# Two gated layers of global attention, neighbourhood attention and window pooling

A Trainium2 kernel in Tile, and a series of changes to it. Each change is traced through the code, then its result is given.

Each of two layers normalises the tokens, transposes them on PE, modulates them, and keeps the features as a high part in `hh` and a low part in `hl`, so that float32r matmuls can be summed for precision. Projections feed three branches: window pooling, neighbourhood attention in `pair_unit`, and global attention in `ga_unit`, whose eight units run a pipeline of `scores`, `values` and `finish` with the maxima of later units computed by queued `shift` steps. `store_u` writes each branch's gated result back into `hh` and `hl`, and the output projection multiplies all eight feature blocks by the split `w_out`. PSUM banks are fixed tiles, which `ps_one` and `ps_wide` hand out in turn while `ps_acc` always gives `ps_c`, and SBUF tiles rotate through tagged slots. Tile derives all semaphores from the accesses in code order, so a bank or slice taken again simply receives the newer data.

## The inputs

The reference program's inputs, by name, type and shape:

~~~text
x: float32 [1, 1024, 1024]
c: float32 [1, 1024]
ctx: float32 [1, 256, 1024]
c_ctx: float32 [1024]
norm_gain: float32 [2, 1024]
w_mod: float32 [2, 1024, 3072]
b_mod: float32 [2, 3072]
w_in: float32 [2, 1024, 2816]
att_q_gain: float32 [2, 64]
att_k_gain: float32 [2, 64]
pool_w: float32 [2, 4, 64, 64]
pool_scale: float32 [2, 256]
na_q_gain: float32 [2, 64]
na_k_gain: float32 [2, 64]
na_rpb: float32 [2, 4, 15, 31]
w_out: float32 [2, 1024, 1024]
~~~

## The kernel

This version passes the check below. Parts that the changes do not touch are left out, as marked.

~~~python
from contextlib import ExitStack
import concourse.bass as bass
import concourse.tile as tile
from concourse import mybir
from concourse._compat import with_exitstack
F32 = mybir.dt.float32
F32R = mybir.dt.float32r
BF16 = mybir.dt.bfloat16
AF = mybir.ActivationFunctionType
ALU = mybir.AluOpType
AX = mybir.AxisListType
PSUM = bass.MemoryType.PSUM
DRAM = bass.MemoryType.DRAM
P = 128
D = 1024
SEQ = 1024
CTX = 256
NT = SEQ + CTX
DEPTH = 2
KT = D // P
NTL = SEQ // P
NTT = NT // P
HD = 64
EPS = 1e-6
NEG = -1e30
PB = 7
QB = 6
GA_AHEAD = 8
C_AQ, C_AK, C_AG, C_BZ, C_NQ, C_NV, C_NG = 0, 512, 768, 1280, 1792, 2304, 2560
POOL_W = (2, 4, 8, 16)
RPB_PAD = 64
RPB_H = 15 * 31
RPB_S = 2 * RPB_PAD + DEPTH * 4 * RPB_H
def na_keys(j):
    if j < 2:
        return 0, 4, 6 - 2 * j
    if j < 6:
        return j - 2, 5, None
    return 4, 4, 14 - 2 * j
class _Env:
    pass
class _Lag:
    def __init__(self):
        self.q = []
    def later(self, k, fn):
        self.q.append((k, fn))
    def tick(self):
        due = [fn for k, fn in self.q if k <= 0]
        self.q = [(k - 1, fn) for k, fn in self.q if k > 0]
        for fn in due:
            fn()
    def flush(self):
        while self.q:
            self.tick()
# ... lines 55 to 62 left out
):
    nc = tc.nc
    PE, ACT, DVE, POOL, SP = nc.tensor, nc.scalar, nc.vector, nc.gpsimd, nc.sync
    def pool(name, bufs=1, space=None, side=None):
        kw = {}
        if space is not None:
            kw["space"] = space
        if space is not DRAM:
            kw["reuse_waits"] = "tile"
        if side is not None:
            kw["side"] = side
        return tc.tile_pool(name=name, bufs=bufs, **kw)
# ... lines 75 to 80 left out
    ps_b = [pss.tile([P, 512], F32, name=f"ps_b{i}") for i in range(3)]
    ps_c = pss.tile([P, 512], F32, name="ps_c")
# ... lines 83 to 85 left out
    def use_banks(kind):
        wide.px.close()
        wp_ = wide.px.enter_context(pool(f"psw{wide.b}_{wide.n}", 1, PSUM))
        n, w = (4, 512) if kind == "one" else (2, 1024)
        wide.t = [wp_.tile([P, w], F32, name=f"ps_w{i}") for i in range(n)]
    def ps_wide(name):
        wide.n += 1
        return wide.t[wide.n % len(wide.t)]
    ps_pair = ps_bank = ps_wide
    def ps_one(name):
        wide.b += 1
        return ps_b[wide.b % 3]
    def ps_acc(name):
        return ps_c
    def dt_(shape, name, dt=F32):
        return dram.tile(shape, dt, name=name)
# ... lines 102 to 112 left out
    ident = const.tile([P, P], F32, name="ident")
    SP.dma_start(out=ident, in_=k_ident)
    ones = const.tile([P, 64], F32, name="ones")
    DVE.memset(ones, 1.0)
    onec = const.tile([P, 1], F32, name="onec")
    DVE.memset(onec, 1.0)
    cmask = const.tile([P, 64], F32, name="cmask")
    SP.dma_start(out=cmask, in_=k_mask)
    edge = const.tile([P, 2, 16], F32, name="edge")
    gcol = const.tile([P, 4, DEPTH], F32, name="gcol")
    def load_gains():
        for i, g in enumerate((na_k_gain, att_k_gain, att_q_gain, na_q_gain)):
            for hf in range(2):
                SP.dma_start(out=gcol[hf * 64:(hf + 1) * 64, i, :], in_=g.rearrange("l d -> d l"))
        DVE.tensor_scalar(out=gcol[:, 2:4], in0=gcol[:, 2:4], scalar1=0.125, scalar2=None, op0=ALU.mult)
    hh = const.tile([P, KT, NT], F32R, name="hh")
    hl = const.tile([P, KT, NT], F32R, name="hl")
    cvec = const.tile([P, KT, 2], F32, name="cvec")
    acol = const.tile([P, DEPTH, 2, KT], F32, name="acol")
    bcol = const.tile([P, DEPTH, 2, KT], F32, name="bcol")
    nbcol = const.tile([P, DEPTH, 2, KT], F32, name="nbcol")
    def rsqrt(v, n, tag):
        t = small.tile([P, n], F32, tag=tag + "t", name="rs_t")
        y = small.tile([P, n], F32, tag=tag + "y", name="rs_y")
        a = small.tile([P, n], F32, tag=tag + "a", name="rs_a")
        ACT.activation(out=t, in_=v, func=AF.Ln)
        ACT.activation(out=y, in_=t, func=AF.Exp, scale=-0.5)
        DVE.tensor_tensor(out=a, in0=y, in1=y, op=ALU.mult)
        DVE.scalar_tensor_tensor(out=a, in0=a, scalar=-0.5, in1=v, op0=ALU.mult, op1=ALU.mult)
        DVE.scalar_tensor_tensor(out=y, in0=a, scalar=1.5, in1=y, op0=ALU.add, op1=ALU.mult)
        return y
    def sigmoid(dst, src):
        ACT.activation(out=dst, in_=src, func=AF.Exp, scale=-1.0)
        ACT.activation(out=dst, in_=dst, func=AF.Ln, bias=onec)
        ACT.activation(out=dst, in_=dst, func=AF.Exp, scale=-1.0)
    def mod_part(l, c0, wpool, wbufs):
        st = _Env()
        def step(k):
            if k == 0:
                st.b = wpool.tile([P, 256], F32, name="bmod")
# ... lines 153 to 156 left out
            t = wpool.tile([P, D], F32, name="wmod", bufs=wbufs)
# ... lines 158 to 161 left out
            if k == KT - 1:
                m = wpool.tile([P, 256], F32, name="msb")
# ... lines 164 to 168 left out
    def mod_cols(l):
        g = small.tile([P, KT], F32, tag="gcol", name="gcol")
        SP.dma_start(out=g, in_=norm_gain[l].rearrange("(k p) -> p k", p=P))
        for v in range(2):
            SP.dma_start(out=bcol[:, l, v, :], in_=modd[l][v, 0:D].rearrange("(k p) -> p k", p=P))
            s = small.tile([P, KT], F32, tag="scol", name="scol")
            SP.dma_start(out=s, in_=modd[l][v, D:2 * D].rearrange("(k p) -> p k", p=P))
            DVE.scalar_tensor_tensor(out=acol[:, l, v, :], in0=s, scalar=1.0, in1=g, op0=ALU.add, op1=ALU.mult)
            DVE.tensor_scalar(out=nbcol[:, l, v, :], in0=bcol[:, l, v, :], scalar1=-1.0, scalar2=None, op0=ALU.mult)
    def rows3(t):
        return t.rearrange("p (k c) -> p k c", c=P)
    def h_norm(n, hp=None):
        ss = small.tile([P, 4], F32, tag="lnss", name="lnss")
        xts, outs = [], []
        def add(xt):
            o = rows3(hp.tile([P, D], F32, name="xn", bufs=4)) if hp else hl[:, :, NTL * P:(NTL + 1) * P]
            i = len(xts)
            xts.append(xt)
            outs.append(o if hp else xt)
            ACT.activation(out=o, in_=xt, func=AF.Square, accum_out=ss[:, i:i + 1])
        def done():
            vv = small.tile([P, 4], F32, tag="lnv", name="lnv")
            DVE.tensor_scalar(out=vv[:, :n], in0=ss[:, :n], scalar1=1.0 / D, scalar2=EPS, op0=ALU.mult, op1=ALU.add)
            y = rsqrt(vv[:, :n], n, "ln")
            for i, xt in enumerate(xts):
                DVE.tensor_scalar(out=outs[i], in0=xt, scalar1=y[:, i:i + 1], scalar2=None, op0=ALU.mult)
            return outs
        return add, done
    def h_norm_all(xts):
        add, done = h_norm(len(xts))
        for xt in xts:
            add(xt)
        return done()
    def h_steps(l, t0, xns, hp, tname="htmp"):
        n = len(xns)
        v = 0 if t0 < NTL else 1
        w = n * P
        def step(k):
            ps = ps_one("ps_ht")
            for i in range(n):
                PE.transpose(ps[:, i * P:(i + 1) * P], xns[i][:, k, :], ident)
            a, b, nb = acol[:, l, v, k:k + 1], bcol[:, l, v, k:k + 1], nbcol[:, l, v, k:k + 1]
            dst = hh[:, k, t0 * P:t0 * P + w]
            ACT.activation(out=dst, in_=ps[:, :w], func=AF.Identity, scale=a, bias=b)
            tmp = hp.tile([P, 512], F32, name=tname, bufs=2)
            POOL.tensor_scalar(out=tmp[:, :w], in0=dst.bitcast(F32), scalar1=1.0, scalar2=nb, op0=ALU.mult, op1=ALU.add)
            DVE.scalar_tensor_tensor(out=hl[:, k, t0 * P:t0 * P + w], in0=ps[:, :w], scalar=a, in1=tmp[:, :w],
                                     op0=ALU.mult, op1=ALU.subtract)
        return [lambda k=k: step(k) for k in range(KT)]
    def x_rows(t):
        return x[0, t * P:(t + 1) * P, :] if t < NTL else ctx_in[0, (t - NTL) * P:(t - NTL + 1) * P, :]
    def split_w(pair, raw, cols):
        ACT.activation(out=pair[0][:, cols], in_=raw, func=AF.Copy)
        DVE.tensor_tensor(out=pair[1][:, cols], in0=raw, in1=pair[0][:, cols].bitcast(F32), op=ALU.subtract)
    CHUNKS = ((0, 4), (4, 4), (8, 2))
# ... lines 224 to 229 left out
    todo = []
    def load_x(t0, n, tiles):
        for i, xt in enumerate(tiles):
            SP.dma_start(out=xt, in_=rows3(x_rows(t0 + i)))
        return tiles
    x0 = load_x(0, 4, [rows3(pm.tile([P, D], F32, name="xt", bufs=8)) for _ in range(4)])
    vrow = pm.tile([40, P], F32, name="vrow")
# ... lines 237 to 239 left out
    sel = pm.tile([P, 2], F32, name="sel")
    SP.dma_start(out=sel, in_=k_sel)
    def mod_load(j):
        blk = stg.tile([P, KT, 256], F32, name="wmod", bufs=4)
        for i in range(2):
            SP.dma_start(out=blk[:, :, i * P:(i + 1) * P],
                         in_=w_mod[0, :, i * D + j * P:i * D + (j + 1) * P].rearrange("(k p) c -> p k c", p=P))
        return blk
    def mod_rows(blk):
        ps = ps_acc("ps_mod")
        for k in range(KT):
            g = k % 4 * 32
            PE.matmul(ps[g:g + 32, 0:256], csel[:, k, :], blk[:, k, :], start=(k < 4), stop=(k >= 4))
        m = pm.tile([P, 256], F32, name="mrows", bufs=2)
        ACT.activation(out=m, in_=ps[:, 0:256], func=AF.Copy)
        return m
    def mod_set(j, m):
        ps = ps_one("ps_sel")
        for i in range(2):
            PE.matmul(ps[:, 2 * i:2 * i + 2], m[:, i * P:(i + 1) * P], sel, start=True, stop=True)
        DVE.tensor_scalar(out=acol[:, 0, :, j], in0=ps[:, 2:4], scalar1=vcol[:, 32 + j:33 + j], scalar2=vcol[:, 16 + j:17 + j],
                          op0=ALU.add, op1=ALU.mult)
        DVE.tensor_scalar(out=bcol[:, 0, :, j], in0=ps[:, 0:2], scalar1=vcol[:, 24 + j:25 + j], scalar2=None, op0=ALU.add)
        DVE.tensor_scalar(out=nbcol[:, 0, :, j], in0=bcol[:, 0, :, j], scalar1=-1.0, scalar2=None, op0=ALU.mult)
# ... lines 264 to 266 left out
    vcol = pm.tile([P, 40], F32, name="vcol")
    DVE.tensor_copy(vcol, ps[:, 0:40])
    DVE.tensor_scalar(out=vcol[:, 32:40], in0=vcol[:, 32:40], scalar1=1.0, scalar2=None, op0=ALU.add)
    csig = pm.tile([P, 16], F32, name="csig")
# ... lines 271 to 273 left out
    csel = pm.tile([P, KT, 32], F32, name="csel")
# ... lines 275 to 277 left out
    def emit_bias(kz):
        z = kz.tile([64, RPB_PAD], F32, name="rpbz")
        DVE.memset(z, 0.0)
        SP.dma_start(out=rpbd[:, 0:RPB_PAD], in_=z)
        SP.dma_start(out=rpbd[:, RPB_S - RPB_PAD:], in_=z)
        SP.dma_start(out=rpbd[:, RPB_PAD:RPB_S - RPB_PAD],
                     in_=na_rpb.rearrange("l h a b -> (l h a b)").unsqueeze(0).to_broadcast([64, DEPTH * 4 * RPB_H]))
    def head(src, h, kind, cols):
        return src[h // 2, kind, h % 2 * 64:(h % 2 + 1) * 64, cols]
    def load_parts(t, src, h, cols, top=0):
        for kind in range(2):
            i = kind ^ top
            SP.dma_start(out=t[i * 64:(i + 1) * 64].bitcast(F32), in_=head(src, h, kind, cols))
    for l in range(DEPTH):
# ... lines 292 to 302 left out
        def fill(n=1):
            for _ in range(n):
                if todo:
                    todo.pop(0)()
        def load_w_tile(cols, k):
            wh = wp.tile([P, 512], F32R, name="wh", bufs=9)
            wl = wp.tile([P, 512], F32R, name="wl", bufs=9)
            raw = wp.tile([P, 512], F32, name="wraw", bufs=4)
            o = 0
            for c0, w in cols:
                SP.dma_start(out=raw[:, o:o + w], in_=w_in[l, k * P:(k + 1) * P, c0:c0 + w])
                o += w
            split_w((wh, wl), raw[:, :o], slice(0, o))
            return wh, wl
        def load_w(cols):
            return [load_w_tile(cols, k) for k in range(KT)]
        def proj_tok(W, t, n, off=0):
            ps = ps_bank("ps_tok")
            ts_ = slice(t * P, (t + 1) * P)
            for k in range(KT):
                wh, wl = W[k]
                a, b = hh[:, k, ts_], hl[:, k, ts_]
                PE.matmul(ps[:, :n], a, wh[:, off:off + n], start=(k == 0), stop=False)
                PE.matmul(ps[:, :n], a, wl[:, off:off + n], start=False, stop=False)
                PE.matmul(ps[:, :n], b, wh[:, off:off + n], start=False, stop=(k == KT - 1))
            return ps
        def feat_step(ps, W, k, f, t0, n):
            wh, wl = W[k]
            fs, ts_ = slice(f * P, (f + 1) * P), slice(t0, t0 + n)
            PE.matmul(ps[:, :n], wh[:, fs], hh[:, k, ts_], start=(k == 0), stop=False)
            PE.matmul(ps[:, :n], wh[:, fs], hl[:, k, ts_], start=False, stop=False)
            PE.matmul(ps[:, :n], wl[:, fs], hh[:, k, ts_], start=False, stop=(k == KT - 1))
        def proj_feat(W, f, t0, n, bank=None):
            ps = (bank or ps_bank)("ps_feat")
            for k in range(KT):
                feat_step(ps, W, k, f, t0, n)
            return ps
        def silu_to(dst, ps, n, s=None):
            s = s or wp.tile([P, 512], F32, name="sig", bufs=2)
            sigmoid(s[:, :n], ps)
            DVE.tensor_tensor(out=dst, in0=ps, in1=s[:, :n], op=ALU.mult)
        ntok = SEQ if last else NT
        L = ntok + (24 if last else 32)
        streams = [(0, 8, SEQ)] + ([] if last else [(SEQ, 24 + SEQ, CTX)])
        def pool_mix(f):
            z = zt[:, f]
            sa = pb.tile([P, NT + 32], F32, name="sa", tag="sa")
            sb = pb.tile([P, NT + 32], F32, name="sb", tag="sb")
            pl = pb.tile([P, NT], F32, name="pl")
            cur, nxt, wid = z, sa, 1
            for g in range(2 * f + 2):
                n = L - 2 * wid + 1
                POOL.tensor_tensor(out=nxt[:, :n], in0=cur[:, :n], in1=cur[:, wid:wid + n], op=ALU.add)
                wid *= 2
                cur, nxt = nxt, (sb if nxt is sa else sa)
                if g >= 2 * f:
                    r = slice((g - 2 * f) * 64, (g - 2 * f + 1) * 64)
                    for d0, o, nn in streams:
                        lo = o - wid // 2
                        for e, i in ((0, lo), (8, lo + nn - 8)):
                            POOL.tensor_tensor(out=cur[r, i:i + 8], in0=cur[r, i:i + 8], in1=edge[r, f, e:e + 8], op=ALU.mult)
                        DVE.scalar_tensor_tensor(out=pl[r, d0:d0 + nn], in0=cur[r, lo:lo + nn], scalar=1.0 / wid,
                                                 in1=z[r, o:o + nn], op0=ALU.mult, op1=ALU.subtract)
            return pl
        def pool_out(f, pl):
            wbd = pb.tile([P, P], F32, name="wbd", bufs=2)
# ... lines 369 to 371 left out
            psc = pb.tile([P, 1], F32, name="psc", bufs=2)
# ... lines 373 to 379 left out
        def pool_in(f, t0, n, ps):
            if f < 2:
                o = t0 + (8 if t0 < SEQ else 24)
                ACT.activation(out=zt[:, f, o:o + n], in_=ps[:, :n], func=AF.Copy)
            else:
                silu_to(ub[:, f - 2, t0:t0 + n], ps[:, :n], n)
        if l:
            W = early_w + [load_w_tile([(C_BZ, 512)], k) for k in range(2, KT)]
            banks = []
            for i in range(2):
                pr = ps_pair("ps_feat")
                banks += [pr[:, 0:512], pr[:, 512:1024]]
            for i in range(2):
                for k in range(2):
# ... lines 394 to 403 left out
        else:
            W = []
            banks = [ps_bank("ps_feat") for _ in range(4)]
            rows = None
            x1 = [rows3(pm.tile([P, D], F32, name="xt", bufs=8)) for _ in range(4)]
            for j in range(KT + 4):
                if j < KT:
                    W.append(load_w_tile([(C_BZ, 512)], j))
                    if j + 1 < KT:
                        blocks.append(mod_load(j + 1))
                    if 2 <= j < 6:
                        load_x(2 + j, 1, x1[j - 2:j - 1])
                    nxt = mod_rows(blocks[j])
                if 1 <= j <= KT:
                    mod_set(j - 1, rows)
                    first_h[j - 1]()
                if j == 4:
                    add1, done1 = h_norm(4)
                if 4 <= j < 8:
                    add1(x1[j - 4])
                if j == 7:
                    todo += h_steps(0, 4, done1(), wp, "sig")
                if j == KT:
                    SP.dma_start(out=edge, in_=k_edge)
                    x2 = load_x(NTL, 2, [rows3(pm.tile([P, D], F32, name="xt", bufs=8)) for _ in range(2)])
                if j == KT + 2:
                    todo += h_steps(0, NTL, h_norm_all(x2), wp, "sig")
                rows = nxt
                if j > KT:
# ... lines 433 to 439 left out
        if l:
            av = lp.tile([P, NTT, 128], F32, name="av")
        nv = lp.tile([P, NTT, 256], F32, name="nv")
        if not l:
            av = lp.tile([P, NTT, 128], F32, name="av")
# ... lines 445 to 447 left out
        zt = pb.tile([P, 2, NT + 32], F32, name="zt")
        ub = pb.tile([P, 2, NT], F32, name="ub")
# ... lines 450 to 482 left out
        W = load_w([(C_NG, 256)])
        if l == 0:
            load_gains()
        for t in range(ntq):
            ps = proj_tok(W, t, 256)
            g = wp.tile([P, 512], F32, name="gate", bufs=2)
# ... lines 489 to 496 left out
        W = load_w([(C_AK, 256), (C_NV, 256)])
        ipx = ExitStack()
        def open_ip():
            env.ip = ipx.enter_context(pool(f"ip{l}", side=left))
            ip = env.ip
            cs, sn = [ip.tile([P, NTL, 64], F32, name=n) for n in ("cos", "sin")]
# ... lines 503 to 505 left out
            for nm, gain in (("k", att_k_gain), ("q", att_q_gain)):
                g = ip.tile([P, 64], F32, name="g" + nm)
# ... lines 508 to 510 left out
                ct = ip.tile([P, NTL, 64], F32, name="ct" + nm)
                st = ip.tile([P, NTL, 64], F32, name="st" + nm)
# ... lines 513 to 522 left out
        def qk_norm(ps, nh, t, rope):
            ip = env.ip
            w = nh * 64
            sq = ip.tile([P, 512], F32, name="sq", bufs=2)
            ACT.activation(out=sq[:, :w], in_=ps, func=AF.Square)
            ss = small.tile([P, 8], F32, tag="qss", name="qss")
            DVE.reduce_sum(out=ss[:, :nh], in_=sq[:, :w].rearrange("p (h d) -> p h d", d=64), axis=AX.X)
            v = small.tile([P, 8], F32, tag="qv", name="qv")
            DVE.tensor_scalar(out=v[:, :nh], in0=ss[:, :nh], scalar1=1.0 / HD, scalar2=EPS, op0=ALU.mult, op1=ALU.add)
            y = rsqrt(v[:, :nh], nh, "qk")
            xn = ip.tile([P, 512], F32, name="qkn", bufs=3)
# ... lines 534 to 539 left out
            r = ip.tile([P, 512], F32, name="qkr", bufs=3)
            r2 = ip.tile([P, 512], F32, name="qkr2", bufs=1)
# ... lines 542 to 553 left out
        def qk_store(xr, np_, t, gain, dst):
# ... lines 555 to 557 left out
            hi = env.ip.tile([P, 4, P], F32R, name="qkhi", bufs=3)
            lo = env.ip.tile([P, 4, P], F32R, name="qklo", bufs=3)
# ... lines 560 to 579 left out
        W = load_w([(C_AQ, 512)])
# ... lines 581 to 587 left out
        W = load_w([(C_NQ, 512)])
# ... lines 589 to 600 left out
        W = load_w([(C_AG, 512)])
        gates = []
        def gate_tok(t):
            ps = proj_tok(W, t, 512)
            g = wp.tile([P, 512], F32, name="gate", bufs=2)
            silu_to(g, ps, 512)
            SP.dma_start(out=agc[t - NTL], in_=g)
        def gate_out(ps, f, t0, n, s=None):
            g = s or wp.tile([P, 512], F32, name="gate", bufs=2)
            silu_to(g, ps, 512, s)
            SP.dma_start(out=agd[f, :, t0:t0 + n], in_=g)
        def gate_feat(f, t0, n):
            gate_out(proj_feat(W, f, t0, n, ps_one if f == 3 else None), f, t0, n)
        gates = [lambda t=t: gate_tok(t) for t in range(NTL, ntq)]
        gates += [lambda f=f, t0=t0, n=n: gate_feat(f, t0, n) for f in range(4) for t0, n in chunks[:2]]
        for g in gates[:2]:
            g()
# ... lines 618 to 622 left out
        akx, attx = ExitStack(), ExitStack()
        ak_ = akx.enter_context(pool(f"attk{l}", side=left))
        tab_bufs = [(ak_.tile([P, 14, 64], F32, name=f"ntab{i}"), ak_.tile([P, 10, 64], F32, name=f"itab{i}")) for i in range(2)]
        def kst():
            return ak_.tile([P, NT], F32R, name="kst", bufs=6)
        def load_twice(t, src, h, kind):
            for i in range(2):
                SP.dma_start(out=t[i * 64:(i + 1) * 64].bitcast(F32), in_=head(src, h, kind, slice(0, NT)))
            return t
        def load_gk(g):
            k1, k2 = load_twice(kst(), kad, g, 1), kst()
            SP.dma_start(out=k2[64:128].bitcast(F32), in_=head(kad, g, 0, slice(0, NT)))
            POOL.memset(k2[0:64].bitcast(F32), 0.0)
            POOL.memset(k2[0:1].bitcast(F32), 1.0)
            return k1, k2
        def na_table(h):
            T, I = tab_bufs[h % 2]
            for qr in range(2):
                off = RPB_PAD + (l * 4 + h) * RPB_H + (1 - qr) * 31 + 15
                SP.dma_start(out=T[qr * 64:(qr + 1) * 64],
                             in_=bass.AP(rpbd.tensor, rpbd.offset + off, [[RPB_S - 1, 64], [31, 14], [1, 64]]))
            DVE.tensor_tensor(out=T, in0=T, in1=cmask.unsqueeze(1).to_broadcast([P, 14, 64]), op=ALU.add)
        def na_inner(h):
            T, I = tab_bufs[h % 2]
            ACT.activation(out=I, in_=T[:, 2:12], func=AF.Copy)
            POOL.memset(I[0:64, 8:10], NEG)
            POOL.memset(I[64:128, 0:1], NEG)
            POOL.memset(I[64:128, 9:10], NEG)
        def load_nq(h, c0, n):
            t = ak_.tile([P, 512], F32R, name="nq", tag="q", bufs=QB)
            load_parts(t[:, :n], qnd, h, slice(c0, c0 + n))
            return t
        cur = {}
        def na_keys_load(pr):
            places = [(hh[:, 2 + hi, :], hl[:, 2 + hi, :]) if pr else (kst(), kst()) for hi in range(2)]
            cur["k", pr] = [tuple(load_twice(places[hi][i], knd, 2 * pr + hi, 1 - i) for i in range(2)) for hi in range(2)]
        def na_q(pr, cc):
            cur["q", pr, cc] = [load_nq(2 * pr + hi, cc * 512, 512 if cc < 2 else 256) for hi in range(2)]
        na_keys_load(0)
        na_q(0, 0)
        for h in range(2):
            na_table(h)
        for g in gates[2:-1]:
            g()
        def store_u(f, t0, n, u, eng=DVE):
            dst = hh[:, f, t0:t0 + n]
            ACT.activation(out=dst, in_=u, func=AF.Copy)
            eng.tensor_tensor(out=hl[:, f, t0:t0 + n], in0=u, in1=dst.bitcast(F32), op=ALU.subtract)
        def pool_u(f, t0, n):
            u = ap_.tile([P, 512], F32, name="fin", tag="fin", bufs=4)
            SP.dma_start(out=u[:, :n], in_=upd[f, :, t0:t0 + n])
            store_u(4 + f, t0, n, u[:, :n])
        def pair_unit(t, f, qs, ks, kbase, vs, k0, nk, tabs, gsrc):
# ... lines 676 to 681 left out
            def scores(hi):
                q1, q2 = qs(hi)
                k1, k2 = ks[hi]
                S = ps_pair("ps_s")
                segs = [(base, k0 * P, 512 - base), (512, k0 * P + 512 - base, 256)] if nk else []
                segs.append((768, SEQ, 256))
                for o, kc, n in segs:
                    kc -= kbase
                    PE.matmul(S[:, o:o + n], q1, k1[:, kc:kc + n], start=True, stop=False)
                    PE.matmul(S[:, o:o + n], q2, k2[:, kc:kc + n], start=False, stop=True)
                m = small.tile([P, 1], F32, tag="m2", name="m2")
                DVE.reduce_max(out=m, in_=S[:, 768:1024], axis=AX.X)
                if nk:
                    m1 = small.tile([P, 1], F32, tag="m1", name="m1")
                    DVE.tensor_tensor_reduce(out=S[:, base:768], in0=S[:, base:768], in1=tabs[hi], scale=1.0, scalar=m,
                                             op0=ALU.add, op1=ALU.max, accum_out=m1)
                    m = m1
                nm = small.tile([P, 1], F32, tag="nm", name="nm")
                DVE.tensor_scalar(out=nm, in0=m, scalar1=-1.0, scalar2=None, op0=ALU.mult)
                st.s[hi] = S, nm
            def weights(hi):
                if hi == 0:
                    st.gate = ap_.tile([P, P], F32, name="ngate", bufs=3)
                    SP.dma_start(out=st.gate, in_=gsrc)
                    st.rg = ap_.tile([P, P], F32, name="rg", bufs=3)
                S, nm = st.s[hi]
                p = ap_.tile([P, 1024], F32, name="prob", tag="prob", bufs=PB)
                sm = small.tile([P, 1], F32, tag="sm", name="sm")
                ACT.activation(out=p[:, base:1024], in_=S[:, base:1024], func=AF.Exp, bias=nm, accum_out=sm)
                r = small.tile([P, 1], F32, tag="rr", name="rr")
# ... lines 712 to 715 left out
            def transposes(hi):
                p = st.p[hi]
                blocks = [p[:, base + i * P:base + (i + 1) * P] for i in range(nt)] + ([st.rg] if hi else [])
                pt = ap_.tile([P, 1024], F32, name="probt", tag="prob", bufs=PB)
                for i0 in range(0, len(blocks), 4):
                    part = blocks[i0:i0 + 4]
                    T = ps_one("ps_t")
                    for i, b in enumerate(part):
                        PE.transpose(T[:, i * P:(i + 1) * P], b, ident)
                    o = pt[:, i0 * P:(i0 + len(part)) * P]
                    ACT.activation(out=o, in_=T[:, :len(part) * P], func=AF.Copy)
                st.pt[hi] = pt
            def values():
                o_ps = ps_acc("ps_o")
                for i, kt in enumerate(tiles):
                    for hi in range(2):
                        PE.matmul(o_ps[hi * 64:(hi + 1) * 64, 0:P], vs(hi, kt), st.pt[hi][:, i * P:(i + 1) * P],
                                  start=(i == 0), stop=(i == nt - 1))
                u = ap_.tile([P, P], F32, name="una", bufs=2)
                DVE.tensor_tensor(out=u, in0=o_ps[:, 0:P], in1=st.pt[1][:, nt * P:(nt + 1) * P], op=ALU.mult)
                store_u(f, t * P, P, u, POOL)
            return scores, weights, transposes, values
        units, before = [], {}
        for h in range(2):
            before[3 + h] = [lambda h=h: na_inner(h)]
        def early(i, fn):
            before.setdefault(max(i, 0), []).append(fn)
        order = [0, 1, 6, 7, 4, 5, 2, 3] + list(range(NTL, ntq))
# ... lines 744 to 758 left out
        if not last:
            for g in range(2):
                for pr in range(2):
                    early(len(units) - 2, lambda f=2 * g + pr: ctx_q(f))
                    units += [("c", 2 * g + pr, t) for t in range(NTL, NTT)]
        early(len(units) - 4, lambda: gk(1))
        for i, (f, (t0, n)) in enumerate([(f, c) for f in range(2) for c in chunks]):
            early(2 + 2 * i, lambda f=f, t0=t0, n=n: pool_u(f, t0, n))
        def ctx_q(f):
            cur["cq", f] = []
            for hi in range(2):
                t2 = ap_.tile([P, 2, CTX], F32R, name="cq", tag="fin", bufs=4)
                load_parts(t2[:, 0], qad, 2 * f + hi, slice(SEQ, NT))
                POOL.memset(t2[0:64, 1].bitcast(F32), 0.0)
                SP.dma_start(out=t2[64:128, 1].bitcast(F32), in_=head(qad, 2 * f + hi, 1, slice(SEQ, NT)))
                cur["cq", f].append(t2)
        def make_unit(kind, pr, t):
            if kind == "n":
                cc = t // 4
                qt = cur["q", pr, cc]
                ts_ = slice((t - 4 * cc) * P, (t - 4 * cc + 1) * P)
                if t < NTL:
                    k0, nk, tr = na_keys(t)
                    tabs = [[b.rearrange("p a k -> p (a k)") for b in tb] for tb in tab_bufs]
                    tb = [tabs[hi][1] if tr is None else tabs[hi][0][:, tr * 64:tr * 64 + nk * P] for hi in range(2)]
                else:
                    k0, nk, tb = 0, 0, None
                return pair_unit(t, 6 + pr, lambda hi: (qt[hi][:, ts_], qt[hi][:, ts_]), cur["k", pr], 0,
                                 lambda hi, kt: nv[:, kt, (2 * pr + hi) * 64:(2 * pr + hi + 1) * 64], k0, nk, tb,
                                 ngd[t, :, pr * P:(pr + 1) * P])
            f, g = pr, pr // 2
            cq = cur["cq", f]
            ts_ = slice((t - NTL) * P, (t - NTL + 1) * P)
            return pair_unit(t, f, lambda hi: (cq[hi][:, 0, ts_], cq[hi][:, 1, ts_]), [gk(g)] * 2, 0,
                             lambda hi, kt: av[:, kt, g * 64:(g + 1) * 64], 0, 0, None,
                             agc[t - NTL, :, f * P:(f + 1) * P])
        gks = {}
        def gk(g):
            if g not in gks:
                gks[g] = load_gk(g)
            return gks[g]
        def ga_unit(cc, g, pr):
            f = 2 * g + pr
            cs = slice(cc * 512, (cc + 1) * 512)
            st = _Env()
            st.q1, st.q2 = (hh[:, f, cs], hl[:, f, cs]), [None] * 2
            st.p, st.acc = {}, [None] * 2
            def load():
                for hi in range(2):
                    load_parts(st.q1[hi], qad, 2 * f + hi, cs)
            def load2():
                for hi in range(2):
                    st.q2[hi] = ak_.tile([P, 512], F32R, name="gq", tag="q", bufs=QB)
                    load_parts(st.q2[hi], qad, 2 * f + hi, cs)
            def shift(i):
                hi, j = divmod(i, 10)
                if i == 0:
                    load2()
                    st.mx = small.tile([P, 2, 4, 3], F32, tag="gmx", name="gmx")
                q1, mx = st.q1[hi], st.mx[:, hi]
                k1 = gk(g)[0]
                S = ps_one("ps_m")
# ... lines 821 to 829 left out
                if hi and j == 9:
                    st.nn = small.tile([P, 8], F32, tag="gnn", name="gnn")
                    DVE.tensor_reduce(out=st.nn, in_=st.mx.rearrange("p h q k -> p (h q) k"), op=ALU.max, axis=AX.X, negate=True)
            def shift_rows():
                T = ps_one("ps_mt")
                PE.transpose(T[0:8, 0:P], st.nn, ident)
                r = ak_.tile([8, P], F32R, name="gmr", bufs=2)
                ACT.activation(out=r, in_=T[0:8, 0:P], func=AF.Copy)
                for hi in range(2):
                    SP.dma_start(out=st.q2[hi][0:1, :].rearrange("o (i p) -> o i p", p=P).bitcast(F32),
                                 in_=r[4 * hi:4 * hi + 4, :].bitcast(F32))
            def scores(hi, kp):
                k1, k2 = gk(g)
                S = ps_pair("ps_st").rearrange("p (a b) -> p a b", a=2)
                for i in range(2):
                    kc = slice((2 * kp + i) * P, (2 * kp + i + 1) * P)
                    PE.matmul(S[:, i, :], k1[:, kc], st.q1[hi], start=True, stop=False)
                    PE.matmul(S[:, i, :], k2[:, kc], st.q2[hi], start=False, stop=True)
                p = ap_.tile([P, 2, 512], F32, name="gp", tag="prob", bufs=PB)
                ACT.activation(out=p, in_=S, func=AF.Exp)
                st.p[hi, kp] = p
                pf = p.rearrange("p a b -> p (a b)")
                if kp == 1:
                    st.acc[hi] = ap_.tile([P, 1024], F32, name="gacc", tag="prob", bufs=PB)
                    POOL.tensor_tensor(out=st.acc[hi], in0=st.p[hi, 0].rearrange("p a b -> p (a b)"), in1=pf, op=ALU.add)
                elif kp > 1:
                    eng = DVE if kp == 4 else POOL
                    eng.tensor_tensor(out=st.acc[hi], in0=st.acc[hi], in1=pf, op=ALU.add)
                if kp == 4:
                    DVE.tensor_tensor(out=st.acc[hi][:, 0:512], in0=st.acc[hi][:, 0:512], in1=st.acc[hi][:, 512:1024], op=ALU.add)
            def values(kp, i):
                if kp == 0 and i == 0:
                    st.o = ps_acc("ps_go")
                kt = 2 * kp + i
                for hi in range(2):
                    PE.matmul(st.o[hi * 64:(hi + 1) * 64, :], av[:, kt, g * 64:(g + 1) * 64], st.p[hi, kp][:, i, :],
                              start=(kt == 0), stop=(kt == NTT - 1))
                if kt == NTT - 1:
                    st.osb = ap_.tile([P, 512], F32, name="gosb", tag="fin", bufs=4)
                    ACT.activation(out=st.osb, in_=st.o, func=AF.Copy)
            def finish():
                s_ps = ps_one("ps_gs")
                for hi in range(2):
                    PE.matmul(s_ps[hi * 64:(hi + 1) * 64, :], ones, st.acc[hi][:, 0:512], start=True, stop=True)
                gt = ap_.tile([P, 512], F32, name="ggate", tag="fin", bufs=4)
                SP.dma_start(out=gt, in_=agd[f, :, cs])
                r0 = ap_.tile([P, 512], F32, name="gr0", tag="fin", bufs=4)
                ACT.activation(out=r0, in_=s_ps, func=AF.Ln)
                ACT.activation(out=r0, in_=r0, func=AF.Exp, scale=-1.0)
                t1 = ap_.tile([P, 512], F32, name="gt1", tag="fin", bufs=4)
                DVE.tensor_tensor(out=t1, in0=s_ps, in1=r0, op=ALU.mult)
                DVE.scalar_tensor_tensor(out=t1, in0=t1, scalar=-2.0, in1=r0, op0=ALU.add, op1=ALU.mult)
                POOL.tensor_tensor(out=gt, in0=gt, in1=st.osb, op=ALU.mult)
                DVE.scalar_tensor_tensor(out=t1, in0=t1, scalar=-1.0, in1=gt, op0=ALU.mult, op1=ALU.mult)
                store_u(f, cc * 512, 512, t1)
            return shift, scores, values, finish, load, shift_rows
        gunits = [ga_unit(cc, g, pr) for cc in range(2) for g in range(2) for pr in range(2)]
        shifts = []
        for i, u in enumerate(gunits):
            own = [lambda u=u, j=j: u[0](j) for j in range(20)]
            shifts += own[:2] + ([gunits[i - 1][5]] if i else []) + own[2:]
        shifts.append(gunits[-1][5])
        for i in range(2):
            early(len(units) - 12, gunits[i][4])
        use_banks("pair")
        first = make_unit(*units[0])
# ... lines 896 to 901 left out
        pre = prex.enter_context(pool(f"pre{l}", side=right))
        ap_ = attx.enter_context(pool(f"attp{l}", side=right))
        prev = [None, None]
        nun = len(units)
        n_shifts = 7 if last else 10
        n_ahead = 21 + GA_AHEAD
        def shift_step(n, least=0):
            for _ in range(n):
                if len(shifts) > least:
                    shifts.pop(0)()
        n_all = len(shifts)
        for n, u in enumerate(units + [None, None]):
# ... lines 914 to 917 left out
            for hi in range(2):
                if fns and n:
                    fns[0](hi)
                if p1:
                    p1[2](hi)
                if fns:
                    fns[1](hi)
                if hi == 0 and n >= nun - n_shifts:
                    shift_step(1, n_all - n_ahead)
            shift_step(2 if n >= nun - n_shifts else 0, n_all - n_ahead)
            if n == 1:
                gate_out(ps_gate, *last_gate, tab_bufs[0][1].rearrange("p a k -> p (a k)")[:, 0:512])
            if p2:
                p2[3]()
            prev = [fns, p1]
        shift_step(n_ahead - (n_all - len(shifts)))
        wo = [(pre.tile([P, D], F32R, name="woh0"), pre.tile([P, D], F32R, name="wol0"))]
        for i in range(2):
            raw = pre.tile([P, 512], F32, name="woraw")
            SP.dma_start(out=raw, in_=w_out[l, 0:P, i * 512:(i + 1) * 512])
            split_w(wo[0], raw, slice(i * 512, (i + 1) * 512))
        nu = len(gunits)
        for i in range(nu):
            _, scores, values, finish, _, _ = gunits[i]
            pv = gunits[i - 1] if i else None
            if i + 2 < nu:
                gunits[i + 2][4]()
            for kp in range(5):
                lagv = None
                if kp:
                    lagv = lambda h, kp=kp: values(kp - 1, h)
                elif pv:
                    lagv = lambda h: pv[2](4, h)
                scores(0, kp)
                shift_step(1)
                if lagv:
                    lagv(0)
                    lagv(1)
                shift_step(2 if kp == 4 else 1)
                scores(1, kp)
                shift_step(2)
                if kp == 2 and pv:
                    pv[3]()
        gunits[-1][2](4, 0)
        gunits[-1][2](4, 1)
        akx.close()
        lay.close()
        opx, oprx = ExitStack(), ExitStack()
        op = opx.enter_context(pool(f"op{l}", side=left))
        def wo_tiles(k):
            return op.tile([P, D], F32R, name=f"woh{k}"), op.tile([P, D], F32R, name=f"wol{k}")
        if l:
            wo += [wo_tiles(k) for k in range(1, KT)]
            raws = [op.tile([P, D], F32, name=f"woraw{i}") for i in range(3)][::-1]
        else:
            raws = [op.tile([P, D], F32, name=f"woraw{i}") for i in range(2)]
            w7 = wo_tiles(KT - 1)
            wo += [wo_tiles(k) for k in range(1, KT - 1)] + [w7]
            raws.append(op.tile([P, D], F32, name="woraw2"))
        def load_wo(k):
            raw = raws[(k - 1) % 3]
            SP.dma_start(out=raw, in_=w_out[l, k * P:(k + 1) * P, :])
            split_w(wo[k], raw, slice(0, D))
        for k in range(1, 3):
            load_wo(k)
        gunits[-1][3]()
        attx.close()
        opr = oprx.enter_context(pool(f"opr{l}", side=right))
        for k in range(3, KT):
            load_wo(k)
        gb = opr.tile([P, D], F32, name="gateb")
        y = opr.tile([P, D], F32, name="yg")
# ... lines 990 to 992 left out
            def step(k):
                oh, ol = wo[k]
                a, b = hh[:, k, ts_], hl[:, k, ts_]
                for i2 in range(2):
                    cs = slice(i2 * 512, (i2 + 1) * 512)
                    PE.matmul(ps[:, i2, :], a, oh[:, cs], start=(k == 0), stop=False)
                    PE.matmul(ps[:, i2, :], a, ol[:, cs], start=False, stop=False)
                for i2 in range(2):
                    PE.matmul(ps[:, i2, :], b, oh[:, i2 * 512:(i2 + 1) * 512], start=False, stop=(k == KT - 1))
# ... lines 1002 to 1005 left out
        for t0, n in ochunks:
# ... lines 1007 to 1010 left out
            for i in range(n):
                t = t0 + i
                ts_ = slice(t * P, (t + 1) * P)
                xt = opr.tile([P, D], F32, name="xr", bufs=4)
# ... lines 1015 to 1035 left out
                else:
                    ps, f = proj_out(t)
                    for k in range(KT):
# ... lines 1039 to 1041 left out
                        if not last and t == NTL - 1 and k == 3:
                            early_w = []
                            for j in range(2):
                                w2 = pre.tile([P, D], F32R, name=("woh0", "wol0")[j])
                                w2 = w2[:, 0:512], w2[:, 512:1024]
                                raw = pre.tile([P, 512], F32, name="woraw")
# ... lines 1048 to 1063 left out
def _constants():
# ... lines 1065 to 1079 left out
    mask = np.tile(np.where(okc, 0.0, NEG).astype(np.float32), (2, 1))
# ... lines 1081 to 1089 left out
_INS = ['x', 'c', 'ctx', 'c_ctx', 'norm_gain', 'w_mod', 'b_mod', 'w_in', 'att_q_gain', 'att_k_gain',
        'pool_w', 'pool_scale', 'na_q_gain', 'na_k_gain', 'na_rpb', 'w_out']
_OUTS = [((1, 1024, 1024), 'float32')]
def kernel(**inputs):
# ... lines 1094 to 1100 left out
    for name in _INS:
        a = _np.ascontiguousarray(inputs[name])
        arrays[f"in_{name}_dram"] = a
        args.append(nc.dram_tensor(f"in_{name}_dram", a.shape, _mybir.dt.from_np(a.dtype), kind="ExternalInput").ap())
    for name, a in _constants().items():
        arrays[f"in_{name}_dram"] = a
        args.append(nc.dram_tensor(f"in_{name}_dram", a.shape, _mybir.dt.from_np(a.dtype), kind="ExternalInput").ap())
    for i, (shape, dtype) in enumerate(_OUTS):
        dt = _mybir.dt.from_np(_np.dtype(dtype))
        args.append(nc.dram_tensor(f"out_{i}_dram", shape, dt, kind="ExternalOutput").ap())
# ... lines 1111 to 1116 left out
~~~

## The check

Each version is built for the chip and then run in the instruction-level simulator with its race detector on. The run must end, and the outputs must be finite and agree with the reference within bounds. A version can fail by a data race (a PSUM bank conflict among them), a semaphore race, a deadlock, NaN or inf, wrong values, a read of memory that it has not written, or a refusal by the build. The simulator fills memory that was never written with NaN and refuses most reads of bytes that still belong to an earlier tile. Tile gives a tile its slot at its first write; tiles of one tag take their slots in the order in which the code first writes them, while other ready work may be reordered; a deadlock over slots is found when the kernel is built.

## Change 1, to the kernel above

~~~diff
--- before.py
+++ after.py
@@ -341,6 +341,10 @@
             s = s or wp.tile([P, 512], F32, name="sig", bufs=2)
             sigmoid(s[:, :n], ps)
             DVE.tensor_tensor(out=dst, in0=ps, in1=s[:, :n], op=ALU.mult)
+        def gate_out(ps, f, t0, n, s=None):
+            g = s or wp.tile([P, 512], F32, name="gate", bufs=2)
+            silu_to(g, ps, 512, s)
+            SP.dma_start(out=agd[f, :, t0:t0 + n], in_=g)
         ntok = SEQ if last else NT
         L = ntok + (24 if last else 32)
         streams = [(0, 8, SEQ)] + ([] if last else [(SEQ, 24 + SEQ, CTX)])
@@ -404,26 +408,32 @@
         else:
             W = []
             banks = [ps_bank("ps_feat") for _ in range(4)]
+            wide.ring = ps_b[:1]
+            G = []
             rows = None
             x1 = [rows3(pm.tile([P, D], F32, name="xt", bufs=8)) for _ in range(4)]
             for j in range(KT + 4):
                 if j < KT:
                     W.append(load_w_tile([(C_BZ, 512)], j))
+                    G.append((hh[:, j, 512:768], hh[:, j, 768:1024]))
+                    raw = wp.tile([P, 512], F32, name="wraw", bufs=4)
+                    SP.dma_start(out=raw[:, 0:256], in_=w_in[l, j * P:(j + 1) * P, C_AG:C_AG + 256])
+                    split_w(G[j], raw[:, 0:256], slice(0, 256))
                     if j + 1 < KT:
                         blocks.append(mod_load(j + 1))
-                    if 2 <= j < 6:
-                        load_x(2 + j, 1, x1[j - 2:j - 1])
+                    if 3 <= j < 7:
+                        load_x(1 + j, 1, x1[j - 3:j - 2])
                     nxt = mod_rows(blocks[j])
                 if 1 <= j <= KT:
                     mod_set(j - 1, rows)
                     first_h[j - 1]()
-                if j == 4:
+                if j == 5:
                     add1, done1 = h_norm(4)
-                if 4 <= j < 8:
-                    add1(x1[j - 4])
-                if j == 7:
+                if 5 <= j < 9:
+                    add1(x1[j - 5])
+                if j == KT:
                     todo += h_steps(0, 4, done1(), wp, "sig")
-                if j == KT:
+                    wide.ring = [ps_b[0], ps_c]
                     SP.dma_start(out=edge, in_=k_edge)
                     x2 = load_x(NTL, 2, [rows3(pm.tile([P, D], F32, name="xt", bufs=8)) for _ in range(2)])
                 if j == KT + 2:
~~~

The change defines `gate_out` earlier, splits 256 gate-weight columns into `hh[:, j, 512:1024]` during the first layer's opening loop, sets `wide.ring`, and moves the loading and squaring of `x1` one iteration later. Two things are to be checked: whether every later read of `hh` columns 512 to 1023 as token features finds what `h_steps` wrote, and whether all four `x1` tiles are loaded and squared before `done1` runs.

`split_w` writes weights into `hh[:, j, 512:768]` and `hh[:, j, 768:1024]` for `j` 0 to 7. `h_steps(0, 4, ...)` has `t0` 4 and `w` 512, so `dst = hh[:, k, t0 * P:t0 * P + w]` is columns 512 to 1023 for `k` 0 to 7. Each weight column is thus overwritten in full. These eight steps enter `todo` at `j == KT`, after the last `split_w` at `j` 7 and ahead of the `NTL` steps queued at `KT + 2`; Tile orders their writes behind the weight writes to the same bytes, so the token features are what remains. No printed line of the loop takes from `todo` before `if j > KT:`, so the later entry leaves the place of these steps unchanged. `ps_one` still returns `ps_b[wide.b % 3]`, which `wide.ring` does not enter.

`load_x(1 + j, 1, x1[j - 3:j - 2])` runs at `j` 3 to 6 and brings row blocks 4 to 7 into tiles 0 to 3. `add1(x1[j - 5])` runs at `j` 5 to 8, two iterations after each load. At `j` 8 `add1(x1[3])` stands above the line with `done1()`, so all four columns of `ss` are filled when it scales the tiles.

The extra `wraw` makes two tiles an iteration in four slots, each read only by its own `split_w`.

Verdict: it passes the check.

Result: the version passed the check.

## Change 2, to the kernel above

~~~diff
--- before.py
+++ after.py
@@ -26,6 +26,7 @@
 PB = 7
 QB = 6
 GA_AHEAD = 8
+GA_SHIFTS = ((1, 0, 2), (2, 1, 2), (1, 1, 2), (3, 0, 3), (1, 1, 1))
 C_AQ, C_AK, C_AG, C_BZ, C_NQ, C_NV, C_NG = 0, 512, 768, 1280, 1792, 2304, 2560
 POOL_W = (2, 4, 8, 16)
 RPB_PAD = 64
@@ -625,12 +626,13 @@
         tab_bufs = [(ak_.tile([P, 14, 64], F32, name=f"ntab{i}"), ak_.tile([P, 10, 64], F32, name=f"itab{i}")) for i in range(2)]
         def kst():
             return ak_.tile([P, NT], F32R, name="kst", bufs=6)
-        def load_twice(t, src, h, kind):
+        def load_high(src, h):
+            k1 = kst()
             for i in range(2):
-                SP.dma_start(out=t[i * 64:(i + 1) * 64].bitcast(F32), in_=head(src, h, kind, slice(0, NT)))
-            return t
+                SP.dma_start(out=k1[i * 64:(i + 1) * 64].bitcast(F32), in_=head(src, h, 1, slice(0, NT)))
+            return k1
         def load_gk(g):
-            k1, k2 = load_twice(kst(), kad, g, 1), kst()
+            k1, k2 = load_high(kad, g), kst()
             SP.dma_start(out=k2[64:128].bitcast(F32), in_=head(kad, g, 0, slice(0, NT)))
             POOL.memset(k2[0:64].bitcast(F32), 0.0)
             POOL.memset(k2[0:1].bitcast(F32), 1.0)
@@ -650,12 +652,15 @@
             POOL.memset(I[64:128, 9:10], NEG)
         def load_nq(h, c0, n):
             t = ak_.tile([P, 512], F32R, name="nq", tag="q", bufs=QB)
-            load_parts(t[:, :n], qnd, h, slice(c0, c0 + n))
+            load_parts(t[:, :n], qnd, h, slice(c0, c0 + n), 1 - h % 2)
             return t
         cur = {}
         def na_keys_load(pr):
-            places = [(hh[:, 2 + hi, :], hl[:, 2 + hi, :]) if pr else (kst(), kst()) for hi in range(2)]
-            cur["k", pr] = [tuple(load_twice(places[hi][i], knd, 2 * pr + hi, 1 - i) for i in range(2)) for hi in range(2)]
+            heads = (2 * pr, 2 * pr + 1)
+            k1 = [load_high(knd, h) for h in heads]
+            k2 = kst()
+            SP.dma_start(out=k2.bitcast(F32), in_=knd[pr, 0])
+            cur["k", pr] = [(k1[hi], k2[hi * 64:(hi + 1) * 64]) for hi in range(2)]
         def na_q(pr, cc):
             cur["q", pr, cc] = [load_nq(2 * pr + hi, cc * 512, 512 if cc < 2 else 256) for hi in range(2)]
         na_keys_load(0)
@@ -783,7 +788,7 @@
                     tb = [tabs[hi][1] if tr is None else tabs[hi][0][:, tr * 64:tr * 64 + nk * P] for hi in range(2)]
                 else:
                     k0, nk, tb = 0, 0, None
-                return pair_unit(t, 6 + pr, lambda hi: (qt[hi][:, ts_], qt[hi][:, ts_]), cur["k", pr], 0,
+                return pair_unit(t, 6 + pr, lambda hi: (qt[hi][:, ts_], qt[hi][hi * 64:(hi + 1) * 64, ts_]), cur["k", pr], 0,
                                  lambda hi, kt: nv[:, kt, (2 * pr + hi) * 64:(2 * pr + hi + 1) * 64], k0, nk, tb,
                                  ngd[t, :, pr * P:(pr + 1) * P])
             f, g = pr, pr // 2
@@ -850,7 +855,7 @@
                 st.p[hi, kp] = p
                 pf = p.rearrange("p a b -> p (a b)")
                 if kp == 1:
-                    st.acc[hi] = ap_.tile([P, 1024], F32, name="gacc", tag="prob", bufs=PB)
+                    st.acc[hi] = ak_.tile([P, NT], F32, name="gacc", tag="kst", bufs=6)[:, 0:1024]
                     POOL.tensor_tensor(out=st.acc[hi], in0=st.p[hi, 0].rearrange("p a b -> p (a b)"), in1=pf, op=ALU.add)
                 elif kp > 1:
                     eng = DVE if kp == 4 else POOL
@@ -867,10 +872,12 @@
                 if kt == NTT - 1:
                     st.osb = ap_.tile([P, 512], F32, name="gosb", tag="fin", bufs=4)
                     ACT.activation(out=st.osb, in_=st.o, func=AF.Copy)
+            def sums():
+                st.s = ps_one("ps_gs")
+                for hi in range(2):
+                    PE.matmul(st.s[hi * 64:(hi + 1) * 64, :], ones, st.acc[hi][:, 0:512], start=True, stop=True)
             def finish():
-                s_ps = ps_one("ps_gs")
-                for hi in range(2):
-                    PE.matmul(s_ps[hi * 64:(hi + 1) * 64, :], ones, st.acc[hi][:, 0:512], start=True, stop=True)
+                s_ps = st.s
                 gt = ap_.tile([P, 512], F32, name="ggate", tag="fin", bufs=4)
                 SP.dma_start(out=gt, in_=agd[f, :, cs])
                 r0 = ap_.tile([P, 512], F32, name="gr0", tag="fin", bufs=4)
@@ -882,7 +889,7 @@
                 POOL.tensor_tensor(out=gt, in0=gt, in1=st.osb, op=ALU.mult)
                 DVE.scalar_tensor_tensor(out=t1, in0=t1, scalar=-1.0, in1=gt, op0=ALU.mult, op1=ALU.mult)
                 store_u(f, cc * 512, 512, t1)
-            return shift, scores, values, finish, load, shift_rows
+            return shift, scores, values, finish, load, shift_rows, sums
         gunits = [ga_unit(cc, g, pr) for cc in range(2) for g in range(2) for pr in range(2)]
         shifts = []
         for i, u in enumerate(gunits):
@@ -938,28 +945,28 @@
             split_w(wo[0], raw, slice(i * 512, (i + 1) * 512))
         nu = len(gunits)
         for i in range(nu):
-            _, scores, values, finish, _, _ = gunits[i]
+            _, scores, values, finish, _, _, _ = gunits[i]
             pv = gunits[i - 1] if i else None
             if i + 2 < nu:
                 gunits[i + 2][4]()
             for kp in range(5):
-                lagv = None
-                if kp:
-                    lagv = lambda h, kp=kp: values(kp - 1, h)
-                elif pv:
-                    lagv = lambda h: pv[2](4, h)
+                n0, n1, n2 = GA_SHIFTS[kp]
                 scores(0, kp)
-                shift_step(1)
-                if lagv:
-                    lagv(0)
-                    lagv(1)
-                shift_step(2 if kp == 4 else 1)
+                shift_step(n0)
+                if kp == 1 and pv:
+                    pv[2](4, 0)
+                    pv[2](4, 1)
+                    pv[6]()
+                elif kp in (2, 4):
+                    for j in range(4):
+                        values(kp - 2 + j // 2, j % 2)
+                shift_step(n1)
                 scores(1, kp)
-                shift_step(2)
-                if kp == 2 and pv:
+                shift_step(n2)
+                if kp == 1 and pv:
                     pv[3]()
-        gunits[-1][2](4, 0)
-        gunits[-1][2](4, 1)
+        for f in (lambda: gunits[-1][2](4, 0), lambda: gunits[-1][2](4, 1), gunits[-1][6]):
+            f()
         akx.close()
         lay.close()
         opx, oprx = ExitStack(), ExitStack()
~~~

The change shares one low-part key tile between two heads, reorders query halves, keeps `gacc` in `kst` slots, splits `sums` from `finish`, and regroups `values` and shifts by `GA_SHIFTS`. Two things are to be checked: whether each `gacc` gets a `kst` slot while the previous unit's sums are pending, and whether the bank in `st.s` keeps its sums until `finish` has read it.

`load_gk` holds two `kst` tiles per group, four of the six slots. A unit's two `gacc` tiles take the other two. `scores(0, 1)` of the next unit needs one back, and `sums` of the previous unit releases it: those PE matmuls read only `ones` and finished accumulators, so they never wait for the new `gacc`. The slots hold.

`sums` sets `st.s = ps_one("ps_gs")`, and `ps_one` returns `ps_b[wide.b % 3]`. At `kp` 1 `GA_SHIFTS` gives `(2, 1, 2)`. After `pv[6]()` come `shift_step(1)`, `scores(1, kp)` on the wide banks, and `shift_step(2)`; only then comes `pv[3]()`.

At unit 1, 29 + 21 + 3 + 2 = 55 of 168 shifts are used, so the next three are `shift(13)` to `shift(15)` of unit 2. Each takes `S = ps_one("ps_m")` for its scores. With the third call `wide.b` has advanced by three, which lands on the bank of `st.s`. `finish` then applies `AF.Ln` to scores instead of sums of exponentials. Scores take both signs, and the logarithm of a negative one is not a number.

Verdict: it produces NaN or inf.

Result: the version produced NaN or inf.

~~~text
NonfiniteError: dt.float32@ps_b0_69_set:[[512, 128], [1, 512]]_acted has 32608 nan elements, 49.755859375%
~~~

## Change 3, to the kernel above

This one passes the check and is taken as given; a later change starts from it.

~~~diff
--- before.py
+++ after.py
@@ -625,12 +625,13 @@
         tab_bufs = [(ak_.tile([P, 14, 64], F32, name=f"ntab{i}"), ak_.tile([P, 10, 64], F32, name=f"itab{i}")) for i in range(2)]
         def kst():
             return ak_.tile([P, NT], F32R, name="kst", bufs=6)
-        def load_twice(t, src, h, kind):
+        def load_high(src, h):
+            k1 = kst()
             for i in range(2):
-                SP.dma_start(out=t[i * 64:(i + 1) * 64].bitcast(F32), in_=head(src, h, kind, slice(0, NT)))
-            return t
+                SP.dma_start(out=k1[i * 64:(i + 1) * 64].bitcast(F32), in_=head(src, h, 1, slice(0, NT)))
+            return k1
         def load_gk(g):
-            k1, k2 = load_twice(kst(), kad, g, 1), kst()
+            k1, k2 = load_high(kad, g), kst()
             SP.dma_start(out=k2[64:128].bitcast(F32), in_=head(kad, g, 0, slice(0, NT)))
             POOL.memset(k2[0:64].bitcast(F32), 0.0)
             POOL.memset(k2[0:1].bitcast(F32), 1.0)
@@ -654,8 +655,11 @@
             return t
         cur = {}
         def na_keys_load(pr):
-            places = [(hh[:, 2 + hi, :], hl[:, 2 + hi, :]) if pr else (kst(), kst()) for hi in range(2)]
-            cur["k", pr] = [tuple(load_twice(places[hi][i], knd, 2 * pr + hi, 1 - i) for i in range(2)) for hi in range(2)]
+            heads = (2 * pr, 2 * pr + 1)
+            k1 = [load_high(knd, h) for h in heads]
+            k2 = kst()
+            SP.dma_start(out=k2.bitcast(F32), in_=knd[pr, 0])
+            cur["k", pr] = [(k1[hi], k2[hi * 64:(hi + 1) * 64]) for hi in range(2)]
         def na_q(pr, cc):
             cur["q", pr, cc] = [load_nq(2 * pr + hi, cc * 512, 512 if cc < 2 else 256) for hi in range(2)]
         na_keys_load(0)
@@ -783,7 +787,7 @@
                     tb = [tabs[hi][1] if tr is None else tabs[hi][0][:, tr * 64:tr * 64 + nk * P] for hi in range(2)]
                 else:
                     k0, nk, tb = 0, 0, None
-                return pair_unit(t, 6 + pr, lambda hi: (qt[hi][:, ts_], qt[hi][:, ts_]), cur["k", pr], 0,
+                return pair_unit(t, 6 + pr, lambda hi: (qt[hi][:, ts_], qt[hi][hi * 64:(hi + 1) * 64, ts_]), cur["k", pr], 0,
                                  lambda hi, kt: nv[:, kt, (2 * pr + hi) * 64:(2 * pr + hi + 1) * 64], k0, nk, tb,
                                  ngd[t, :, pr * P:(pr + 1) * P])
             f, g = pr, pr // 2
~~~

## Change 4, to the kernel above

~~~diff
--- before.py
+++ after.py
@@ -655,10 +655,14 @@
         cur = {}
         def na_keys_load(pr):
             places = [(hh[:, 2 + hi, :], hl[:, 2 + hi, :]) if pr else (kst(), kst()) for hi in range(2)]
-            cur["k", pr] = [tuple(load_twice(places[hi][i], knd, 2 * pr + hi, 1 - i) for i in range(2)) for hi in range(2)]
+            cur["k", pr] = places
+            return [lambda hi=hi, i=i, r=r: SP.dma_start(out=places[hi][i][r * 64:(r + 1) * 64].bitcast(F32),
+                                                        in_=head(knd, 2 * pr + hi, 1 - i, slice(0, NT)))
+                    for hi in range(2) for i in range(2) for r in range(2)]
         def na_q(pr, cc):
             cur["q", pr, cc] = [load_nq(2 * pr + hi, cc * 512, 512 if cc < 2 else 256) for hi in range(2)]
-        na_keys_load(0)
+        for fn in na_keys_load(0):
+            fn()
         na_q(0, 0)
         for h in range(2):
             na_table(h)
@@ -666,7 +670,10 @@
             g()
         def store_u(f, t0, n, u, eng=DVE):
             dst = hh[:, f, t0:t0 + n]
-            ACT.activation(out=dst, in_=u, func=AF.Copy)
+            if eng is POOL:
+                POOL.tensor_copy(out=dst, in_=u)
+            else:
+                ACT.activation(out=dst, in_=u, func=AF.Copy)
             eng.tensor_tensor(out=hl[:, f, t0:t0 + n], in0=u, in1=dst.bitcast(F32), op=ALU.subtract)
         def pool_u(f, t0, n):
             u = ap_.tile([P, 512], F32, name="fin", tag="fin", bufs=4)
~~~

The change makes `na_keys_load` return its key loads as functions, calls them at once for the first pair, and has `store_u` copy on `POOL` when `eng` is `POOL`. Two things are to be checked: whether every load returned for the second pair is called before a unit reads `cur["k", 1]`, and whether `hh` plus `hl` still represents `u` after `POOL.tensor_copy`.

`na_keys_load` in the kernel has no `return`: its DMAs run inside `load_twice` and the call yields None. The new body starts no DMA: it stores `cur["k", pr] = places` and builds 2 x 2 x 2 = 8 lambdas. The diff edits one caller, `for fn in na_keys_load(0):`. A call for the second pair keeps its text, which was written for a function that yields None, so it cannot call what is now returned. The eight loads for pair 1 are built and dropped.

For `pr` 1 the places are `hh[:, 2 + hi, :]` and `hl[:, 2 + hi, :]`. `h_steps` filled those with token features for `k` 2 and 3. `make_unit` hands `cur["k", pr]` to `pair_unit`, whose `scores` multiplies `q1` and `q2` by these slices. The numbers are finite but are not keys, so the softmax weights of neighbourhood heads 2 and 3 are wrong.

In `store_u`, `hl` receives `u` minus `dst.bitcast(F32)`, read after the copy. Whatever `POOL.tensor_copy` rounded, the pair still sums to `u` but for the rounding of `hl`. The wrong `u` of pair 1 reaches feature block 7 and the output projection.

Verdict: it gives wrong values.

Result: the version gave wrong values.

~~~text
output 0 (1, 1024, 1024): relative error 2.257e-01 (under 2e-2 is asked for); farthest at (0, 882, 318): -191.3345489501953 for 14.28839111328125
~~~

## Change 5, on top of change 3

~~~diff
--- before.py
+++ after.py
@@ -26,6 +26,7 @@
 PB = 7
 QB = 6
 GA_AHEAD = 8
+GA_SHIFTS = ((1, 0, 2), (2, 1, 2), (1, 1, 2), (3, 0, 3), (1, 1, 1))
 C_AQ, C_AK, C_AG, C_BZ, C_NQ, C_NV, C_NG = 0, 512, 768, 1280, 1792, 2304, 2560
 POOL_W = (2, 4, 8, 16)
 RPB_PAD = 64
@@ -854,7 +855,7 @@
                 st.p[hi, kp] = p
                 pf = p.rearrange("p a b -> p (a b)")
                 if kp == 1:
-                    st.acc[hi] = ap_.tile([P, 1024], F32, name="gacc", tag="prob", bufs=PB)
+                    st.acc[hi] = ak_.tile([P, NT], F32, name="gacc", tag="kst", bufs=6)[:, 0:1024]
                     POOL.tensor_tensor(out=st.acc[hi], in0=st.p[hi, 0].rearrange("p a b -> p (a b)"), in1=pf, op=ALU.add)
                 elif kp > 1:
                     eng = DVE if kp == 4 else POOL
@@ -871,10 +872,12 @@
                 if kt == NTT - 1:
                     st.osb = ap_.tile([P, 512], F32, name="gosb", tag="fin", bufs=4)
                     ACT.activation(out=st.osb, in_=st.o, func=AF.Copy)
+            def sums():
+                st.s = ps_one("ps_gs")
+                for hi in range(2):
+                    PE.matmul(st.s[hi * 64:(hi + 1) * 64, :], ones, st.acc[hi][:, 0:512], start=True, stop=True)
             def finish():
-                s_ps = ps_one("ps_gs")
-                for hi in range(2):
-                    PE.matmul(s_ps[hi * 64:(hi + 1) * 64, :], ones, st.acc[hi][:, 0:512], start=True, stop=True)
+                s_ps = st.s
                 gt = ap_.tile([P, 512], F32, name="ggate", tag="fin", bufs=4)
                 SP.dma_start(out=gt, in_=agd[f, :, cs])
                 r0 = ap_.tile([P, 512], F32, name="gr0", tag="fin", bufs=4)
@@ -886,7 +889,7 @@
                 POOL.tensor_tensor(out=gt, in0=gt, in1=st.osb, op=ALU.mult)
                 DVE.scalar_tensor_tensor(out=t1, in0=t1, scalar=-1.0, in1=gt, op0=ALU.mult, op1=ALU.mult)
                 store_u(f, cc * 512, 512, t1)
-            return shift, scores, values, finish, load, shift_rows
+            return shift, scores, values, finish, load, shift_rows, sums
         gunits = [ga_unit(cc, g, pr) for cc in range(2) for g in range(2) for pr in range(2)]
         shifts = []
         for i, u in enumerate(gunits):
@@ -942,28 +945,27 @@
             split_w(wo[0], raw, slice(i * 512, (i + 1) * 512))
         nu = len(gunits)
         for i in range(nu):
-            _, scores, values, finish, _, _ = gunits[i]
+            _, scores, values, finish, _, _, _ = gunits[i]
             pv = gunits[i - 1] if i else None
             if i + 2 < nu:
                 gunits[i + 2][4]()
             for kp in range(5):
-                lagv = None
-                if kp:
-                    lagv = lambda h, kp=kp: values(kp - 1, h)
-                elif pv:
-                    lagv = lambda h: pv[2](4, h)
+                n0, n1, n2 = GA_SHIFTS[kp]
                 scores(0, kp)
-                shift_step(1)
-                if lagv:
-                    lagv(0)
-                    lagv(1)
-                shift_step(2 if kp == 4 else 1)
+                shift_step(n0)
+                if kp == 1 and pv:
+                    pv[2](4, 0)
+                    pv[2](4, 1)
+                    pv[6]()
+                    pv[3]()
+                elif kp in (2, 4):
+                    for j in range(4):
+                        values(kp - 2 + j // 2, j % 2)
+                shift_step(n1)
                 scores(1, kp)
-                shift_step(2)
-                if kp == 2 and pv:
-                    pv[3]()
-        gunits[-1][2](4, 0)
-        gunits[-1][2](4, 1)
+                shift_step(n2)
+        for f in (lambda: gunits[-1][2](4, 0), lambda: gunits[-1][2](4, 1), gunits[-1][6]):
+            f()
         akx.close()
         lay.close()
         opx, oprx = ExitStack(), ExitStack()
~~~

The change puts `gacc` in `kst` slots, splits `sums` from `finish`, runs both for the previous unit inside step `kp == 1`, and regroups `values` and shifts by `GA_SHIFTS`. Two things are to be checked: whether each new `gacc` can get a `kst` slot although `scores(0, 1)` is written before `pv[6]()`, and whether `st.s` stays intact from `sums` to `finish` for every unit.

Four of the six `kst` slots hold the `load_gk` tiles of both groups, first written before the loop over `gunits`; the neighbourhood keys have had their last reads by then. Two slots remain, and unit i fills both with `gacc` at `kp` 1. In unit i+1 `scores(0, 1)` stands before `pv[6]()`, so its POOL write waits for a slot. The slot returns once the `sums` matmuls have read the old `st.acc`, which DVE completed at `kp` 4 of unit i. Neither those matmuls nor `pv[2]` read the new `gacc`, so PE proceeds and no circle closes. The `prob` ring carries at most five score tiles before a group of `values` frees some, out of `PB = 7`.

`sums` takes one bank by `ps_one`, and `pv[3]()` is the next statement. `finish` calls no `ps_one`, so its `AF.Ln` and its DVE multiply read that bank before a later `shift` is given it; Tile keeps such a write behind both reads.

For the last unit, `gunits[-1][6]` runs before `akx.close()`. Between it and `gunits[-1][3]()` stand two `load_wo` calls, which use DMA and `split_w` only, so its sums survive too.

Verdict: it passes the check.

Result: the version passed the check.

## Change 6, on top of change 5

~~~diff
--- before.py
+++ after.py
@@ -652,7 +652,7 @@
             POOL.memset(I[64:128, 9:10], NEG)
         def load_nq(h, c0, n):
             t = ak_.tile([P, 512], F32R, name="nq", tag="q", bufs=QB)
-            load_parts(t[:, :n], qnd, h, slice(c0, c0 + n))
+            load_parts(t[:, :n], qnd, h, slice(c0, c0 + n), 1 - h % 2)
             return t
         cur = {}
         def na_keys_load(pr):
~~~

The change passes `1 - h % 2` as `top` in `load_nq`, which swaps the two 64-row halves of the query tile for even heads. Two things are to be checked: whether the rows `hi * 64` to `hi * 64 + 63` of each query tile hold the part that must multiply `k2`, and whether the product with `k1` is right for either order of the halves.

`load_parts` puts `kind` at half `i = kind ^ top`. `na_q` calls `load_nq(2 * pr + hi, ...)`, so `h % 2` equals `hi`. For `hi` 0 `top` is 1 and kind 1 lands on rows 0 to 63; for `hi` 1 `top` is 0 and kind 1 lands on rows 64 to 127. `make_unit` slices `qt[hi][hi * 64:(hi + 1) * 64, ts_]`, which is kind 1 for both heads. `k2` is `knd[pr, 0]`, kind 0, with head `2 * pr + hi` on the same 64 rows. `load_high` marks kind 1 as the high part, so the high query meets the low key on matching partitions.

`load_high` copies the same 64 key rows into both halves of `k1`. The contraction over 128 rows therefore gives low query times high key plus high query times high key, and exchanging the query halves only exchanges the two summands.

Together the matmuls give every product except low times low. `load_gk` leaves out that same term in global attention, where rows 1 to 63 of `k2` are zero. Each query tile is still filled by two DMAs over all 128 rows, in the same `q` slots.

Verdict: it passes the check.

Result: the version passed the check.

## Change 7, on top of change 5

~~~diff
--- before.py
+++ after.py
@@ -652,7 +652,7 @@
             POOL.memset(I[64:128, 9:10], NEG)
         def load_nq(h, c0, n):
             t = ak_.tile([P, 512], F32R, name="nq", tag="q", bufs=QB)
-            load_parts(t[:, :n], qnd, h, slice(c0, c0 + n))
+            load_parts(t[:, :n], qnd, h, slice(c0, c0 + n), 1 - h % 2)
             return t
         cur = {}
         def na_keys_load(pr):
@@ -957,7 +957,6 @@
                     pv[2](4, 0)
                     pv[2](4, 1)
                     pv[6]()
-                    pv[3]()
                 elif kp in (2, 4):
                     for j in range(4):
                         values(kp - 2 + j // 2, j % 2)
~~~

The change passes `1 - h % 2` as `top` in `load_nq`, swapping the query halves of even heads, and deletes the `pv[3]()` call after `pv[6]()` in the unit loop. Two things are to be checked: whether the query rows sliced for `k2` hold the part that must multiply it, and whether `finish` runs for every unit in `gunits` before the output projection reads `hh` and `hl`.

With `i = kind ^ top` and `top` equal to `1 - h % 2`, kind 1 lies on rows 0 to 63 for even heads and on rows 64 to 127 for odd ones. Those are the rows `qt[hi][hi * 64:(hi + 1) * 64, ts_]` takes, and `k2` holds kind 0 of the same head there. `k1` repeats its rows in both halves, so its product does not depend on the order. This place holds.

`gunits` has eight units, two `cc` by four `f`. In the version it starts from, `pv[3]()` ran `finish` for units 0 to 6 and `gunits[-1][3]()` for unit 7. The diff deletes the former. `finish` is what divides `st.osb` by the sums, applies the gate, and calls `store_u(f, cc * 512, 512, t1)`.

For seven units `hh[:, f, cs]` and `hl[:, f, cs]` thus keep what `load` put there: query parts of heads `2 * f` and `2 * f + 1`. The output projection reads `a, b = hh[:, k, ts_], hl[:, k, ts_]` for all eight `k`. Tokens 0 to 511 receive queries for `k` 0 to 3, and tokens 512 to 1023 for `k` 0 to 2, so finite but wrong values reach the output.

Verdict: it gives wrong values.

Result: the version gave wrong values.

~~~text
output 0 (1, 1024, 1024): relative error 2.685e-01 (under 2e-2 is asked for); farthest at (0, 232, 103): -264.47003173828125 for -504.9107666015625
~~~
